# A change to a kernel

A Trainium2 kernel in raw Bass. Each change is traced through the code before it is run; then its result is given, and at the end why.

## The inputs

From the reference program:

~~~python
D_MODEL = 1024
BATCH = 1
SEQ = 1024
DEPTH = 1
D_LRU = 1024
LRU_HEADS = 16
LRU_BW = D_LRU // LRU_HEADS
RG_C = 8.0
CONV_K = 4
D_SSD = 1024
SSD_HEAD_DIM = 64
SSD_HEADS = D_SSD // SSD_HEAD_DIM
SSD_GROUPS = 4
SSD_STATE = 128
SSD_CHUNK = 128
SSD_CONV_DIM = D_SSD + 2 * SSD_GROUPS * SSD_STATE
D_MIX = D_LRU + D_SSD
IN_COLS = 2 * D_LRU + D_SSD + SSD_CONV_DIM + SSD_HEADS
MOE_GROUPS = 4
EXPERTS_PER_GROUP = 8
N_EXPERTS = MOE_GROUPS * EXPERTS_PER_GROUP
TOP_K = 2
D_EXPERT = 512
MOE_BLOCK = 128
EPS = 1e-6
kernel_name = "hybrid_rglru_ssd_hmoe_trunk"
~~~

The reference program's inputs, by name, type and shape:

~~~text
x: float32 [1, 1024, 1024]
norm_mix: float32 [1, 1024]
w_in: float32 [1, 1024, 5136]
lru_conv_w: float32 [1, 4, 1024]
lru_conv_b: float32 [1, 1024]
lru_wa: float32 [1, 16, 64, 64]
lru_ba: float32 [1, 16, 64]
lru_wx: float32 [1, 16, 64, 64]
lru_bx: float32 [1, 16, 64]
lru_lambda: float32 [1, 1024]
lru_norm: float32 [1, 1024]
ssd_conv_w: float32 [1, 4, 2048]
ssd_conv_b: float32 [1, 2048]
ssd_dt_bias: float32 [1, 16]
ssd_a_log: float32 [1, 16]
ssd_d: float32 [1, 16]
ssd_norm: float32 [1, 1024]
w_out: float32 [1, 2048, 1024]
norm_ffn: float32 [1, 1024]
w_coarse: float32 [1, 1024, 4]
b_coarse: float32 [1, 4]
w_fine: float32 [1, 4, 1024, 8]
b_fine: float32 [1, 4, 8]
w_gate: float32 [1, 32, 1024, 512]
w_up: float32 [1, 32, 1024, 512]
w_down: float32 [1, 32, 512, 1024]
final_norm: float32 [1024]
~~~

## The kernel

This version passes the check below. Parts that the changes do not touch are left out, as marked.

~~~python
from contextlib import ExitStack
import numpy as np
import concourse.bass as bass
from concourse import mybir
F32 = mybir.dt.float32
F32R = mybir.dt.float32r
I32 = mybir.dt.int32
ALU = mybir.AluOpType
ACT = mybir.ActivationFunctionType
AX_X = mybir.AxisListType.X
P = 128
D = 1024
SEQ = 1024
KT = D // P
# ... lines 15 to 21 left out
DE = 512
EPS = 1e-6
DT_COL = 5 * D
# ... lines 25 to 33 stand in the diff
NP, NF, NQ = len(PAIRS), 7, 3
TILES = [("dt", 0)] + [("xbc", j) for j in EARLY]
Z_FIRST, Z_LAST = KT - 2, KT - 1
for _i in range(KT):
    TILES += [("u", _i)] + [("z", Z_FIRST)] * (_i == 0) + [("g", _i)]
TILES += [("z", Z_LAST)]
AT = {tile: 2 * n for n, tile in enumerate(TILES)}
N_GR = 2 * (1 + 5 * KT)
N_RING = 2 * len(TILES)
FIRST_LATE = AT["u", 0]
W_ORDER = [q * KT + k for q in range(2) for k in LRU_ORDER]
# ... lines 45 to 64 left out
    def link(self, ins):
        ins.then_inc(self.sem, 1)
        self.done += 1
        self.eng.wait_ge(self.sem, self.done if self.turn is None else self.turn + self.done)
# ... lines 69 to 73 left out
def link(eng, ins, sem, value):
    ins.then_inc(sem, 1)
    eng.wait_ge(sem, value)
# ... lines 77 to 87 left out
def build(nc, a):
    with ExitStack() as ctx:
# ... lines 90 to 101 left out
        def pair(b):
            return ps[:, b:b + 2, :].rearrange("p b n -> p (b n)")
# ... lines 104 to 123 left out
        XBB = hold(mixer, "XBB", [P, KT, SEQ])
        XH = hold(mixer, "XH", [P, KT, SEQ], F32R)
        XL = hold(mixer, "XL", [P, KT, SEQ], F32R)
        T = hold(mixer, "T", [P, 8 * D])
        raw = hold(mixer, "raw", [P, RAW, GR])
        GH = hold(mixer, "GH", [P, SPL, GR], F32R)
        GL = hold(mixer, "GL", [P, SPL, GR], F32R)
        M = hold(mixer, "M", [P, 6784])
# ... lines 132 to 149 left out
        HRT = [area(1024 * s, D) for s in (0, 1, 3, 2, 4, 5, 6, 7)]
        area = area_of(M)
        TR, AA, TI, A2 = (area(1024 * k, D) for k in range(4))
        HRR = [area(4096 + 1024 * k, D) for k in range(2)]
# ... lines 154 to 161 left out
        sv = {n: XBB[:, 5, 136 * k:136 * (k + 1)] for k, n in
# ... lines 163 to 172 left out
        YLH = hold(second, "YLH", [P, KT, SEQ], F32R)
# ... lines 174 to 180 left out
        RAWX = hold(pairing, "RAWX", [P, 2, GR])
        GXH = hold(pairing, "GXH", [P, GR], F32R)
        GXL = hold(pairing, "GXL", [P, GR], F32R)
        hold(pairing, "over_x1", [P, 3 * KT * SEQ])
        T1H, T1L, T2H, T2L = (hold(pairing, n, [P, KT // 2, 512], F32R)[:, :, :]
                              for n in ("T1H", "T1L", "T2H", "T2L"))
        hold(pairing, "over_raw", [P, (RAW + 2 * SPL) * GR])
        T4H, T4L = (hold(pairing, n, [P, KT // 2, 512], F32R)[:, :, :] for n in ("T4H", "T4L"))
# ... lines 189 to 195 left out
        F12 = XBB[:, 0:2, :].rearrange("p a n -> p (a n)").rearrange("p (k n) -> p k n", n=512)
        k4 = lambda t: t.rearrange("p (k n) -> p k n", n=512)
        F11, F22, F21 = k4(T[:, 2048:4096]), k4(T[:, 6144:8192]), k4(M[:, 2048:4096])
# ... lines 199 to 207 stand in the diff
        F_NAMES = ("a11", "s1", "a12", "s3", "s4", "s2", "a22")
        iota, rowid1 = cst[:, 0:P], cst[:, P:P + 16]
        falling, above = cst[:, P + 16:P + 24], cst[:, P + 24:2 * P + 24]
# ... lines 211 to 239 left out
        vr_ready, vt_mm, acs_mm, row_mm, sp_arg, sp_exp, dt_ready, scr_out = sems(
            "vr_ready", "vt_mm", "acs_mm", "row_mm", "sp_arg", "sp_exp", "dt_ready", "scr_out")
        g_in = [sem(f"g_in{k}") for k in range(RAW)]
        g_lo, g_used = sems("g_lo", "g_used")
        tap_x, cv_x, silu_x = sems("tap_x", "cv_x", "silu_x")
        z_act, z_out, tap_u, u_ready, wblk_in, gt_mm, gate_act = sems(
            "z_act", "z_out", "tap_u", "u_ready", "wblk_in", "gt_mm", "gate_act")
        a2_act, m2_ready, sq_act, lru_done, g_act, lru_g, hr_out, sq_l, accl = sems(
# ... lines 248 to 251 left out
        w_sum, w_hi, w_lo, w_mm = sems("w_sum", "w_hi", "w_lo", "w_mm")
        f_sum, f_hi, f_ready, f_from = xn_ready, xh_ready, xl_ready, TT
# ... lines 254 to 256 left out
        xp_mm, ts_mm, st_mm, yo_mm, y_mm = sems("xp_mm", "ts_mm", "st_mm", "yo_mm", "y_mm")
# ... lines 258 to 261 left out
        hrt_in = [None] + [sem(f"hrt_in{p}") for p in range(1, KT - 1)]
        z_in = sems("z_in0", "z_in1", "z_in2")
        BY_ACT, hi_act, hi_from = range(2, 1 + KT), sq_act, KT
        ylh_act, yll_done, yz, sqs, accs, ysh_act, ysl_done = sems(
# ... lines 266 to 337 left out
        def param(name, i):
            return pv[:, PV[name] + i:PV[name] + i + 1]
        def xb(j):
            return XBX[:, j, :] if j < KT else XBB[:, j - KT, :]
        def chunk_of(c):
# ... lines 343 to 351 stand in the diff
            CONV_BANK[j1], CONV_BANK[j2] = (4, 6) if p % 2 else (2, 0)
        conv_bank = lambda j: CONV_BANK[j]
        pair_banks = lambda p: (4, 5, 6, 7) if p % 2 else (2, 3, 0, 1)
        z_stage = lambda q: XBB[:, 2 + q, :]
        def w_source(p, f):
            sources = {"a11": R11, "a12": R12, "s3": R21, "s4": R12, "a22": R22}
            return SQ[:, :] if f in ("s1", "s2") else w_raw(p, sources[f])
        @block.sync
        def _(sp):
            def x_tile(t):
                sp.dma_start(xall[:, t, :], a["x"][t]).then_inc(x_in[t], 16)
            def granule(at):
                if at < N_RING:
                    name, i = TILES[at // 2]
                    part = at % 2
                    if (name, i) == ("u", 0):
                        part = 1 - part
                    row = {"dt": 0, "z": 1 + 5 * i, "u": 2 + 5 * i, "g": 5 + 5 * i,
                           "xbc": 3 + 5 * (i // 2) + i % 2}[name] * 2 + part
                    source = a["win"][row]
                else:
                    source = a["wout"][at - N_RING]
                sp.dma_start(raw[:, at % RAW, :], source).then_inc(g_in[at % RAW], 16)
            def after(at):
                if at + RAW < N_RING + N_W:
                    sp.wait_ge(g_lo, at + 1)
# ... lines 378 to 407 left out
            def pair_load(p, n):
                q, k = {R11: (0, 0), R21: (1, 0), R22: (1, 1), R12: (0, 1)}[n]
                j = PAIRS[p][q]
                row = 1 + 5 * j if p < NZ else 3 + 5 * (j // 2) + j % 2
                sp.dma_start(w_raw(p, n), a["win"][row * 2 + k]).then_inc(w_in[p % 2], 16)
            def z_store(p):
                for q in range(2):
                    sp.wait_ge(z_act, 2 * p + q + 1)
                    sp.dma_start(z_d[2 * p + q], z_stage(q)).then_inc(z_out, 16)
            def pair_loads(p):
                if p >= 2:
                    sp.wait_ge(w_lo, NF * (p - 1))
                    pair_load(p, R11)
                    pair_load(p, R21)
                sp.wait_ge(w_lo, NF * (p - 1) + F_NAMES.index("a12") + 1)
                pair_load(p, R22)
                sp.wait_ge(w_lo, NF * (p - 1) + F_NAMES.index("s3") + 1)
                pair_load(p, R12)
            blocks(0)
            pair_load(0, R11)
# ... lines 428 to 439 stand in the diff
            pair_loads(3)
            sp.wait_ge(sp_exp, 5)
# ... lines 442 to 445 left out
            pair_loads(4)
            z_store(2)
# ... lines 448 to 457 stand in the diff
            sp.wait_ge(w_lo, NF * NP)
            for n in range(2, RAW):
                granule(FIRST_LATE + n)
            sp.wait_ge(scr_out, 32)
            sp.wait_ge(w_mm, NF * NP)
            decay_rows(0)
            for at in range(FIRST_LATE, first_next):
# ... lines 465 to 472 left out
            for i in range(KT):
# ... lines 474 to 484 left out
                if i >= 1:
                    sp.wait_ge(lru_g, i)
                    sp.dma_start(hr_d[i - 1], HRR[(i - 1) % 2]).then_inc(hr_out, 16)
                after(at + 1)
                after(at + 2)
                if i == 0:
                    sp.wait_ge(z_act, Z_FIRST + 1)
                    sp.dma_start(z_d[Z_FIRST], TI).then_inc(z_out, 16)
                    after(at + 3)
                    after(at + 4)
            def lru_rows(p):
                sp.dma_start(HRT[p], hr_d[LRU_ORDER[p]]).then_inc(hrt_in[p], 16)
# ... lines 497 to 510 left out
            sp.wait_ge(lru_g, 8)
# ... lines 512 to 598 left out
            for t in range(N_EARLY, TT):
                sp.wait_ge(o_ready, ORDER.index(t) + 1)
# ... lines 601 to 604 left out
        def _(pe):
            def granule_mms(at, bank, halves, swapped=False):
                q, w = at % 2, at % SPL
                ks = range(KT // 2)
                pe.wait_ge(g_lo, at + 1)
                for k in ks:
                    col = slice(k * P, (k + 1) * P)
                    kk = (1 - q if swapped else q) * (KT // 2) + k
                    for n, (wp, x) in enumerate(((GH, XH), (GH, XL), (GL, XH))):
                        for h in halves:
                            mm = pe.matmul(ps[:, bank + h, :], wp[:, w, col],
                                           x[:, kk, h * 512:(h + 1) * 512],
                                           start=(q == 0 and k == 0 and n == 0),
                                           stop=(q == 1 and k == KT // 2 - 1 and n == 2))
                return mm
            def dt_mms(q, bank, half, ks=range(KT // 2)):
                pe.wait_ge(g_lo, q + 1)
# ... lines 622 to 629 left out
            def first_mms(q, bank, half):
                pe.wait_ge(g_lo, 2 + q + 1)
# ... lines 632 to 640 left out
            def project(tile, bank):
                for q in range(2):
                    granule_mms(AT[tile] + q, bank, (0, 1)).then_inc(g_used, 1)
# ... lines 644 to 668 left out
            pe.wait_ge(xl_ready, TT)
            for q in range(2):
                dt_mms(q, 7, 1).then_inc(g_used, 1)
# ... lines 672 to 679 stand in the diff
                        mm = pe.matmul(ps[:, 4, c * NH:(c + 1) * NH], VR[:, chunk_of(c)], FOLD,
                                       start=True, stop=True)
                    mm.then_inc(vt_mm, 1)
                if j >= 1:
                    project(("xbc", j), conv_bank(j))
            def decay_sums():
                pe.wait_ge(more_in, 32)
                pe.wait_ge(sp_arg, 2)
                pe.wait_ge(z_act, 1)
                pe.matmul(ps[:, 3, 0:NS], tri[:, :], sv["s"][:, 0:NS], start=True, stop=True)
                pe.matmul(ps[:, 3, NS:2 * NS], ones[:, :], sv["s"][:, 0:NS], start=True,
                          stop=True).then_inc(acs_mm, 1)
            def decay_turns():
                pe.wait_ge(sp_arg, 3)
                pe.wait_ge(z_act, 2)
# ... lines 695 to 698 left out
            def pair_product(p, n, bank, x, start):
                hi, lo = GW[(NF * p + n) % NQ]
                pe.wait_ge(w_lo, NF * p + n + 1)
# ... lines 702 to 709 left out
            def pair_read(p, q):
                if p < NZ:
                    pe.wait_ge(z_act, 2 * p + q + 1)
                else:
# ... lines 714 to 725 stand in the diff
                    pe.wait_ge(f_ready, f_from + 1)
                elif p == 2:
                    pe.wait_ge(sp_exp, 3)
                pair_product(p, 1, b12, (T1H, T1L), True)
# ... lines 730 to 742 stand in the diff
                pair_product(p, 4, b12, XF[1][1], False)
                if p == 1:
# ... lines 745 to 750 stand in the diff
            for p in range(NP):
                pair_project(p)
            def turn_chunk(c):
                if c == 0:
# ... lines 755 to 762 stand in the diff
                    pe.wait_ge(yt_done, c)
                for k in range(KT):
# ... lines 765 to 775 left out
            def states(c):
# ... lines 777 to 786 left out
                if c >= 1:
# ... lines 788 to 792 left out
                    mm.then_inc(yo_mm, 1)
            def gates(i):
                pe.wait_ge(u_ready, i + 1)
# ... lines 796 to 809 left out
            def gate_project(i):
                tile, bank = ("g", i), X_BANK
                granule_mms(AT[tile], bank, (0, 1)).then_inc(g_used, 1)
                gates(i)
                granule_mms(AT[tile] + 1, bank, (0, 1)).then_inc(g_used, 1)
# ... lines 815 to 823 left out
            def half_project(tile, q, bank):
                granule_mms(AT[tile] + q, bank, (0, 1)).then_inc(g_used, 1)
# ... lines 826 to 837 stand in the diff
                    half_project(("g", i), 1, X_BANK)
                else:
                    pe.wait_ge(gate_act, 2 * i)
                    half_project(("u", i), 0, Y_BANK)
                    turn_chunk(i)
                    half_project(("u", i), 1, Y_BANK)
                    states(i)
                    pe.wait_ge(g_act, i)
                    half_project(("g", i), 0, X_BANK)
                    gates(i)
                    half_project(("g", i), 1, X_BANK)
# ... lines 849 to 877 left out
            for n in range(3 * KT):
                k, group = n % KT, n // KT
                at = W_ORDER.index(n) if group == 2 else n
                pe.wait_ge(g_lo, N_RING + at + 1)
# ... lines 882 to 896 left out
                for t in order:
                    if n == 0 and t == 4:
                        pe.wait_ge(z_act, 8)
# ... lines 900 to 913 left out
                if k < KT - 1:
                    mm.then_inc(g_used, 1)
            def last_quarter(t, q):
                for k in (2 * q, 2 * q + 1):
                    if t == 0:
                        pe.wait_ge(g_lo, N_RING + W_ORDER.index(3 * KT + k) + 1)
# ... lines 920 to 1083 left out
            def token_sum(t):
# ... lines 1085 to 1087 left out
                if n == 2:
                    pe.wait_ge(o_ready, ORDER.index(BY_PE[0]) + 1)
# ... lines 1090 to 1100 left out
        def _(act):
# ... lines 1102 to 1104 left out
            def squares(t):
# ... lines 1106 to 1108 left out
                act.activation(stat[:, 1, t:t + 1], stat[:, 0, t:t + 1], ACT.Sqrt,
                               bias=eps[:, 0:1], scale=1.0 / D).then_inc(dev_ready, 1)
# ... lines 1111 to 1119 left out
            act.wait_ge(g_used, 2)
# ... lines 1121 to 1124 left out
            def first_tap(j):
                link(act, act.activation(xb(j), pair(conv_bank(j)), ACT.Identity,
                                         bias=param("ssd_cb", j),
                                         scale=param("ssd_cw", 48 + j)), tap_x, X_NTH[j])
            def silu_tile(j):
                act.wait_ge(cv_x, X_NTH[j])
                act.activation(xb(j), xb(j), ACT.Silu).then_inc(silu_x, 1)
            def conv_first(j):
                act.wait_ge(g_used, AT["xbc", j] + 2)
                first_tap(j)
# ... lines 1135 to 1137 left out
            def pair_out(p, q):
# ... lines 1139 to 1144 left out
                act.activation(z_stage(q), pair(pair_banks(p)[2 * q]), ACT.Silu).then_inc(z_act, 1)
# ... lines 1146 to 1148 left out
            def form_hi(out, source, count):
                act.wait_ge(f_sum, f_from + count)
                act.activation(out, source, ACT.Copy).then_inc(f_hi, 1)
            def weight_hi(p, n):
                f, at = F_NAMES[n], NF * p + n
                if f in SUMS:
                    act.wait_ge(w_sum, 5 * p + SUMS.index(f) + 1)
                else:
                    act.wait_ge(w_in[p % 2], 64 * (p // 2 + 1))
                if at >= NQ:
                    act.wait_ge(w_mm, at + 1 - NQ)
                elif at in GW_SLOT:
                    act.wait_ge(g_used, FIRST_LATE - SPL + GW_SLOT.index(at) + 1)
                act.activation(GW[at % NQ][0], w_source(p, f), ACT.Copy).then_inc(w_hi, 1)
            def pair_copy(p, m):
                act.wait_ge(w_mm, NF * p + (1, 2, 4)[m])
                if p >= 1:
                    act.wait_ge(p_sum, sum_base + 4 * p)
                act.activation((E1, E5, E7)[m][:, :], ps[:, pair_banks(p)[m], :], ACT.Copy
                               ).then_inc(p_copy, 1)
# ... lines 1169 to 1197 stand in the diff
                if PAIRS[p - 1] == (10, 11):
                    act.wait_ge(z_out, 16 * 2 * NZ)
                elif PAIRS[p - 1] == (12, 13):
# ... lines 1201 to 1203 left out
                weight_hi(p, 3)
                if p == 2:
                    act.wait_ge(row_mm, 1)
                    act.activation(EA, pair(0)[0:NH, :], ACT.Exp).then_inc(sp_exp, 1)
                    link(act, act.activation(ACS, pair(0)[0:NH, :], ACT.Copy), sp_exp, 5)
# ... lines 1209 to 1217 left out
                if p == 1:
                    act.wait_ge(sp_arg, 4)
                    link(act, act.activation(colv[:, 2, :, :].rearrange("p c h -> p (c h)"),
                                             sv["p"][:, 0:NS], ACT.Exp), sp_exp, 2)
                    act.activation(decb.rearrange("p c h -> p (c h)"), ps[:, 3, NS:2 * NS],
                                   ACT.Exp).then_inc(sp_exp, 1)
# ... lines 1224 to 1230 left out
            def z_tile(i, bank, scans):
                act.wait_ge(g_used, AT["z", i] + 2)
                wait(act, lru_done, scans)
                act.activation(TI, pair(bank), ACT.Silu).then_inc(z_act, 1)
            def square_lru(i):
                act.wait_ge(lru_g, i + 1)
                act.activation(AA, HRR[i % 2], ACT.Square).then_inc(sq_l, 1)
            def decay_half(c, q):
                act.wait_ge(l_in[q], 16 * (c + 1))
                for j in range(KT):
                    h = KT * q + j
                    ins = act.activation(LQ[q][:, j, :], LQ[q][:, j, :], ACT.Relu, scale=-1.0,
                                         bias=colv[:, 0, c, h:h + 1])
                st.link(ins)
                act.activation(LQ[q], LQ[q], ACT.Exp, scale=-1.0).then_inc(e_ready, 1)
# ... lines 1246 to 1251 stand in the diff
                lo, hi = slice(0, HD), slice(HD, P)
                act.wait_ge(gt_mm, 2 * i + 1)
                act.activation(TR[lo, :], pair(6)[lo, :], ACT.Tanh, bias=prep[lo, 0, one],
                               scale=0.5)
                act.wait_ge(gt_mm, 2 * i + 2)
                link(act, act.activation(TR[hi, :], pair(Y_BANK)[hi, :], ACT.Tanh,
                                         bias=prep[hi, 0, one], scale=0.5), gate_act, 2 * i + 1)
                if i == 0:
                    act.wait_ge(z_out, 16 * (Z_FIRST + 1))
                act.activation(TI[lo, :], pair(6)[hi, :], ACT.Tanh, bias=prep[hi, 1, one],
                               scale=0.5)
                link(act, act.activation(TI[hi, :], pair(Y_BANK)[lo, :], ACT.Tanh,
                                         bias=prep[lo, 4, one], scale=0.5), gate_act, 2 * i + 2)
                wait(act, accl, i)
                st.link(act.activation(AA, TR, ACT.Exp, bias=prep[:, 2, one],
                                       scale=prep[:, 2, one]))
# ... lines 1268 to 1287 stand in the diff
                act.activation(BT.rearrange("p g n -> p (g n)"), ps[:, 6, :], ACT.Copy
                               ).then_inc(bt_ready, 1)
# ... lines 1290 to 1302 stand in the diff
                    lru_tap(i)
                decay_half(i, 1)
# ... lines 1305 to 1307 left out
            for i in range(Z_LAST, KT):
                lru_tap(i)
                square_lru(i - 1)
                if i < KT - 1:
                    turned_b(i)
# ... lines 1313 to 1319 stand in the diff
            weigh_lru(2)
            def deviation(part, bank, count):
                act.wait_ge(ss_mm, count)
                act.activation(stat[:, 3, part], ps[:, bank, 0:TT], ACT.Sqrt, bias=eps[:, 0:1],
                               scale=1.0 / D).then_inc(devo, 1)
            def high_half(n):
                at = N_RING + n
                act.wait_ge(g_in[at % RAW], 16 * (at // RAW + 1))
                if n < SPL:
                    act.wait_ge(g_used, N_RING + n + 1 - SPL)
                elif (n - SPL) % KT == KT - 1:
                    act.wait_ge(pass_mm, n - SPL + 1)
                else:
                    act.wait_ge(g_used, N_RING + (n - SPL) // KT * (KT - 1) + (n - SPL) % KT + 1)
                act.activation(GH[:, n % SPL, :], raw[:, at % RAW, :], ACT.Copy
                               ).then_inc(hi_act, 1)
# ... lines 1336 to 1341 stand in the diff
                act.activation(ACCS if k == 0 else ZB[k % 3] if k < KT - 1 else TI,
                               XBX[:, k, :], ACT.Square).then_inc(sqs, 1)
                if k == 0:
# ... lines 1345 to 1354 stand in the diff
                wait(act, lg_mm, t)
                act.activation(H2T[:, 4 * half:4 * half + 4, :], s3(ps[:, 4 + half, :]),
                               ACT.Copy).then_inc(x2t1 if half else x2t0, 1)
            for t in range(TT):
# ... lines 1359 to 1362 left out
                link(act, act.activation(stat[:, 1, t:t + 1], stat[:, 0, t:t + 1], ACT.Sqrt,
                                         bias=eps[:, 0:1], scale=1.0 / D), dev_ready,
                     TT + t + 1)
                turned_x2(t, 1)
            def to_hi(j, b, at, slot):
# ... lines 1368 to 1370 left out
                act.activation(WH[slot % HL], ring[j], ACT.Copy).then_inc(hi_made, 1)
# ... lines 1372 to 1376 left out
            def rows_hi(b):
                act.wait_ge(xb_mm, b + 1)
                act.activation(XTH[:, :], pair(2), ACT.Copy).then_inc(xt_hi, 1)
            def hidden_hi(b):
                act.wait_ge(hidt_mm, b + 1)
                act.activation(HTH[:, :], ps[:, 4, :], ACT.Copy).then_inc(ht_hi, 1)
            def rows_out(b, used):
                act.wait_ge(ch_used, used)
                wait(act, y_out, b * 16)
                act.activation(YB[:, :], pair(5), ACT.Copy).then_inc(yb_act, 1)
            act.wait_ge(last_mm, TT)
            for buf in range(2):
                act.activation(s3(XBS[buf]), ones[:, :].unsqueeze(1).to_broadcast([P, KT, P]),
                               ACT.Copy, scale=0.0).then_inc(xb_zero, 1)
# ... lines 1391 to 1398 left out
            act.activation(XTH[:, 0:512], ps[:, 2, :], ACT.Copy).then_inc(half_hi, 1)
            act.wait_ge(xb_mm, 1)
            act.activation(XTH[:, 512:1024], ps[:, 3, :], ACT.Copy).then_inc(xt_hi, 1)
# ... lines 1402 to 1439 left out
            for n, t in enumerate(BY_PE):
                for k in range(2):
                    act.activation(DIAG[:, 2 * n + k, :], ident[:, :], ACT.Copy,
                                   scale=wts[:, k, t:t + 1]).then_inc(diag_act, 1)
            act.wait_ge(ch_used, at + 4 * KD)
            act.wait_ge(y_out, last * 16)
            act.activation(YB[:, :], pair(5), ACT.Copy).then_inc(diag_act, 1)
            for t in ORDER:
                if t in BY_PE:
                    act.wait_ge(sum_mm, sum_from + BY_PE.index(t) + 1)
                    rows = pair(PE_BANK[t])
                else:
                    act.wait_ge(x3_ready, ON_DVE.index(t) + 1)
                    rows = X2[:, t, :] if t < TT else ROW_X
                st.link(act.activation(FSQ, rows, ACT.Square, accum_out=stat[:, 4, t:t + 1]))
                act.activation(stat[:, 5, t:t + 1], stat[:, 4, t:t + 1], ACT.Sqrt,
                               bias=eps[:, 0:1], scale=1.0 / D).then_inc(dev3, 1)
        @block.vector
        def _(dve):
# ... lines 1459 to 1475 left out
            for t in range(TT + 2):
                if t < TT:
# ... lines 1478 to 1483 left out
                    dve.scalar_tensor_tensor(xn[t % 3], xall[:, t, :], stat[:, 2, t:t + 1],
                                             pair(6), ALU.mult, ALU.mult).then_inc(xn_ready, 1)
# ... lines 1486 to 1504 left out
            def conv_taps(acc, bank, w, done, count):
                for back in (1, 2, 3):
                    ins = dve.scalar_tensor_tensor(
                        acc[:, back:], pair(bank)[:, 0:SEQ - back], w(3 - back), acc[:, back:],
                        ALU.mult, ALU.add)
                    if back < 3:
                        st.link(ins)
                    else:
                        link(dve, ins, done, count)
            def conv_tile(j):
                dve.wait_ge(tap_x, X_NTH[j])
                conv_taps(xb(j), conv_bank(j), lambda k: param("ssd_cw", 2 * KT * k + j), cv_x,
                          X_NTH[j])
# ... lines 1518 to 1520 left out
            def form_lo(out, source, hi, count):
                dve.wait_ge(f_hi, f_from + count)
                dve.tensor_tensor(out, source, hi.bitcast(F32), ALU.subtract).then_inc(f_ready, 1)
            def pair_sums(p):
                _, b12, b21, b22 = pair_banks(p)
                dve.wait_ge(w_mm, NF * p + 6)
# ... lines 1527 to 1534 left out
                dve.wait_ge(w_mm, NF * p + 7)
                link(dve, dve.tensor_tensor(ps[:, b21, :], ps[:, b21, :], E1[:, :],
                                            ALU.add), p_sum, sum_base + 4 * p + 4)
            whole(F12, 0, 1)
            whole(F11, 0, 0)
            link(dve, dve.tensor_tensor(F11, F12, F11, ALU.subtract), f_sum, f_from + 1)
            whole(F22, 1, 1)
            st.link(dve.tensor_tensor(F12, F22, F12, ALU.subtract))
# ... lines 1543 to 1554 stand in the diff
                th(sv["v"][:, 0:NS]), th(ps[:, 4, 0:NS]),
# ... lines 1556 to 1566 stand in the diff
                th(sv["s"][:, 0:NS]), th(dt), -1.0,
                hrow[:, 1, :].unsqueeze(1).to_broadcast([P, TT, NH]), ALU.mult, ALU.mult),
                sp_arg, 2)
            st.link(dve.tensor_scalar(prep[:, 3, :], sv["out"][:, lam], 4.0, None, ALU.mult))
            st.link(dve.tensor_scalar(prep[:, 2, :], sv["out"][:, lam], -4.0, None, ALU.mult))
# ... lines 1572 to 1576 left out
            link(dve, dve.tensor_copy(by_half(colv[:, 0, :, :]), by_head(ps[:, 3, 0:NS])),
                 sp_arg, 3)
            link(dve, dve.tensor_tensor(by_head(sv["p"][:, 0:NS]), by_head(ps[:, 3, NS:2 * NS]),
                                        by_half(colv[:, 0, :, :]), ALU.subtract), sp_arg, 4)
            dve.wait_ge(sp_exp, 2)
            link(dve, dve.tensor_tensor(colv[:, 2, :, :], colv[:, 2, :, :], th(dt), ALU.mult),
                 dt_ready, 1)
            for p in range(1, NP):
                pair_sums(p)
                for j in PAIRS[p] if p >= NZ else ():
                    conv_tile(j)
            y_of = lambda c: XBX[:, :, chunk_of(c)]
            def combine(c, bank):
# ... lines 1590 to 1592 left out
                if c == 0:
                    link(dve, dve.tensor_tensor(y, s3(pair(bank)), y, ALU.add), yt_done, 1)
                    return
                link(dve, dve.tensor_tensor(EAB, s3(pair(bank)), EAB, ALU.add), yt_done, c + 1)
                link(dve, dve.tensor_tensor(y, EAB, y, ALU.add), comb, c)
            def lru_scale(i):
# ... lines 1599 to 1607 stand in the diff
                hr = HRR[i % 2]
                link(dve, dve.tensor_tensor_scan(hr, AA, TI, 0.0, ALU.mult, ALU.add),
                     lru_done, i + 1)
                dve.wait_ge(g_act, i + 1)
# ... lines 1612 to 1617 stand in the diff
                return table.unsqueeze(2).to_broadcast([P, NH, HD])
            def chunk_tables(c):
                dve.wait_ge(xp_mm, c + 1)
                wait(dve, y_mm, c)
                xt = s3(pair(4), HD)
                dve.tensor_tensor(s3(XDT, HD), xt, per_head(colv[:, 1, c, :]), ALU.mult
                                  ).then_inc(xdt_ready, 1)
                if c < TT - 1:
                    wait(dve, st_mm, c)
                    dve.tensor_tensor(s3(XW, HD), xt, per_head(colv[:, 2, c, :]), ALU.mult
# ... lines 1628 to 1638 left out
            def state(c):
                if c >= 1:
                    dve.wait_ge(yo_mm, c)
# ... lines 1642 to 1652 left out
            def weigh_lru(p):
                k = LRU_ORDER[p]
                dve.wait_ge(ylh_act, p + 1)
                if p == 0:
                    dve.wait_ge(yo_mm, 7)
                if p == KT - 1:
                    dve.wait_ge(ss_mm, 1)
                dve.scalar_tensor_tensor(YLL[p], HRT[p] if k < KT - 2 else HRR[k % 2],
                                         param("lru_norm", k), YLH[:, p, :].bitcast(F32),
                                         ALU.mult, ALU.subtract).then_inc(yll_done, 1)
            dve.wait_ge(more_in, 32)
            dve.wait_ge(wblk_in, 64)
            for q, n in enumerate((1, 4)):
# ... lines 1666 to 1672 stand in the diff
                    lru_taps(i)
                    chunk_tables(i)
# ... lines 1675 to 1680 stand in the diff
                    lru_taps(i)
                state(i)
                chunk_decays(i)
            if Z_LAST:
                combine(Z_LAST - 1, 4)
                lru_scan(Z_LAST - 1)
            for i in range(Z_LAST, KT):
                lru_taps(i)
# ... lines 1689 to 1698 stand in the diff
                    dve.wait_ge(z_in[k % 3], 16 * (k // 3 + 1))
                else:
                    dve.wait_ge(z_act, 8)
# ... lines 1702 to 1704 left out
            weigh_lru(2)
            times_z(0)
            weigh_lru(3)
# ... lines 1708 to 2016 left out
        def _(pool):
            st = Steps(pool, pool_step)
            one = ones[:, 0:1]
            def split(at):
                n = W_ORDER[at - N_RING] if at >= N_RING else None
                r = at % RAW
                hi, lo = (g[:, at % SPL, :] for g in (GH, GL))
                pool.wait_ge(g_in[r], 16 * (at // RAW + 1))
                if n is None:
                    if at in (2, 3):
                        hi, lo = XG[:, 2 * (at - 2), :], XG[:, 2 * (at - 2) + 1, :]
                    elif FIRST_LATE <= at < FIRST_LATE + SPL:
                        last = max(o for o in range(NF * NP) if o % NQ == GW_SLOT[at % SPL])
                        pool.wait_ge(w_mm, last + 1)
                    elif at >= 4:
                        pool.wait_ge(g_used, at - 3 if at < 6 else at + 1 - SPL)
                elif n >= 3 * KT:
                    pool.wait_ge(pass_mm, 2 * TT)
                    hi, lo = (LW[:, q, n - 3 * KT, :] for q in range(2))
                else:
                    n = n if n >= 2 * KT else at - N_RING
                    hi, lo = (g[:, n % SPL, :] for g in (GH, GL))
                    if n < SPL:
                        pool.wait_ge(g_used, N_RING + n + 1 - SPL)
                    elif (n - SPL) % KT == KT - 1:
                        pool.wait_ge(pass_mm, n - SPL + 1)
                    else:
                        pool.wait_ge(g_used, N_RING + (n - SPL) // KT * (KT - 1)
                                     + (n - SPL) % KT + 1)
                if n in BY_ACT:
                    pool.wait_ge(hi_act, hi_from + BY_ACT.index(n) + 1)
                else:
                    st.link(pool.tensor_tensor(hi, raw[:, r, :], one.to_broadcast([P, GR]),
                                               ALU.mult))
                if at < 2:
                    pool.tensor_tensor(s3(hi)[:, :, HD:HD + NH], s3(raw[:, r, :])[:, :, 0:NH],
                                       s3(hi)[:, :, 0:NH].bitcast(F32), ALU.subtract
                                       ).then_inc(g_lo, 1)
                    return
                pool.tensor_tensor(lo, raw[:, r, :], hi.bitcast(F32), ALU.subtract
                                   ).then_inc(g_lo, 1)
# ... lines 2058 to 2074 left out
            def weight_lo(p, n):
                hi, lo = GW[(NF * p + n) % NQ]
                pool.wait_ge(w_hi, NF * p + n + 1)
                pool.tensor_tensor(lo, w_source(p, F_NAMES[n]), hi.bitcast(F32), ALU.subtract
                                   ).then_inc(w_lo, 1)
            def pair_weights(p):
                r = [w_raw(p, n) for n in range(4)]
                pool.wait_ge(w_in[p % 2], 64 * (p // 2 + 1))
                wait(pool, w_lo, NF * p)
# ... lines 2084 to 2087 left out
                pool.wait_ge(w_lo, NF * p + 2)
                weight_sum(p, SQ[:, :], SQ[:, :], r[R11], ALU.subtract, 3)
                weight_lo(p, 2)
                pool.wait_ge(w_lo, NF * p + 3)
# ... lines 2092 to 2096 left out
            for p in range(NP):
                pair_weights(p)
            for at in range(FIRST_LATE, first_next):
                split(at)
            pool.wait_ge(dt_ready, 1)
            for i in range(KT):
                at = AT["u", i] + 2
                ahead = 3 if i == 0 else 1
                for n in range(ahead):
                    split(at + n)
                skip_term(i)
# ... lines 2108 to 2116 stand in the diff
                if 0 < k < KT:
                    add_squares(ACCS, ZB[k % 3] if k < KT - 1 else TI, False, sqs, accs, k, k + 1)
# ... lines 2119 to 2122 left out
            def gather(b, buf, turned):
                wait(pool, xb_mm, turned)
                index = idx_g[:, buf:buf + 1]
                if isinstance(b, int) and b == 0:
                    index = tab_i[:, 1, 0:1]
# ... lines 2128 to 2204 left out
            for n, t in enumerate(ORDER):
# ... lines 2206 to 2208 left out
                rows, index = ((X2[:, t, :], idx_t[:, t:t + 1]) if t < TT
# ... lines 2210 to 2272 left out
~~~

## The check

Each version is built for the chip and then run in the instruction-level simulator with its race detector on. The run must end, and the outputs must be finite and agree with the reference within bounds. A version can fail by a data race, a semaphore race, a deadlock, NaN or inf, wrong values, a read of memory that it has not written, or a refusal by the build. The simulator fills memory that was never written with NaN and refuses most reads of bytes that still belong to an earlier tile. The race detector takes semaphore waits and drains, with what follows from them, as order. Queue order serves between TensorE's matmuls and transposes, except in the row-tile case below; on another engine it does not order a compute instruction's write after an earlier compute instruction's read, whatever the distance. It also counts as data races, when nothing orders them, two engines on one PSUM bank and 32-partition quadrant, reads included; two matmuls from different row tiles of one tiling mode into one bank and quadrant; and two Pool instructions in which different Q7 cores both read or both write the same 16 partitions, the cores being counted from each operand's start partition. A wait on an engine's compute instruction covers its earlier compute instructions. Most reads of SBUF or PSUM bytes last written under another tensor's name are refused, padding included.

## Change 1, to the kernel above

~~~diff
--- before.py
+++ after.py
@@ -25,9 +25,9 @@
 GR = KT * P // 2
 RAW, SPL = 4, 2
 LRU_ORDER = [6, 0, 1, 2, 3, 4, 5, 7]
-EARLY = (0, 1, 2, 3)
+EARLY = (0, 1)
 Z_PAIRS = [(0, 1), (2, 3), (4, 5)]
-X_PAIRS = [(4, 5), (8, 9), (10, 11), (12, 13), (14, 15), (6, 7)]
+X_PAIRS = [(2, 3), (4, 5), (8, 9), (10, 11), (12, 13), (14, 15), (6, 7)]
 PAIRS, NZ = Z_PAIRS + X_PAIRS, len(Z_PAIRS)
 X_SEQ = list(EARLY) + [j for pair in X_PAIRS for j in pair]
 X_NTH = {j: n + 1 for n, j in enumerate(X_SEQ)}
@@ -199,9 +199,9 @@
         half = KT // 2
         x_part = lambda t, k, h: t[:, half * k:half * (k + 1), 512 * h:512 * (h + 1)]
         XF = [[(x_part(XH, k, h), x_part(XL, k, h)) for h in range(2)] for k in range(2)]
-        GW = [(GH[:, 0, :], GL[:, 0, :]), (GXH[:, :], GXL[:, :]), (GH[:, 1, :], GL[:, 1, :])]
-        GW_SLOT = (0, 2)
-        W_RING = [RAWX[:, 0, :], RAWX[:, 1, :]] + [raw[:, n, :] for n in (2, 3, 0, 1)]
+        GW = [(GXH[:, :], GXL[:, :]), (GH[:, 0, :], GL[:, 0, :]), (GH[:, 1, :], GL[:, 1, :])]
+        GW_SLOT = (1, 2)
+        W_RING = [RAWX[:, 0, :], RAWX[:, 1, :]] + [raw[:, n, :] for n in range(RAW)]
         w_raw = lambda p, n: W_RING[(4 * p + n) % len(W_RING)]
         R11, R21, R22, R12 = range(4)
         SUMS = ("s1", "s3", "s2", "s4")
@@ -343,9 +343,8 @@
             return slice(c * P, (c + 1) * P)
         s3 = lambda t, n=P: t.rearrange("p (a n) -> p a n", n=n)
         X_BANK, Y_BANK = 0, 2
-        u_bank = lambda i: Y_BANK if i else 4
         first_next = AT["u", 0] + 2
-        CONV_BANK = {0: 5, 1: 2, 2: 0, 3: 6}
+        CONV_BANK = {0: 5, 1: 0}
         for p, (j1, j2) in enumerate(PAIRS):
             if p < NZ:
                 continue
@@ -428,12 +427,12 @@
             pair_load(0, R21)
             for at in range(FIRST_LATE - RAW):
                 after(at)
-            for at, (p, n) in ((6, (0, R22)), (7, (0, R12)), (8, (1, R11)), (9, (1, R21))):
-                sp.wait_ge(g_lo, at + 1)
-                pair_load(p, n)
             sp.wait_ge(xl_ready, TT)
             for n, t in enumerate(XF[0][1]):
                 sp.dma_start(corner_d[n], t.bitcast(F32)).then_inc(corner_out, 16)
+            for at, (p, n) in ((2, (1, R11)), (3, (1, R21)), (4, (0, R22)), (5, (0, R12))):
+                sp.wait_ge(g_lo, at + 1)
+                pair_load(p, n)
             for p in range(1, 3):
                 pair_loads(p)
             z_store(0)
@@ -448,10 +447,9 @@
             for p in range(5, NP - 1):
                 pair_loads(p)
             pair_loads(NP - 1)
-            sp.wait_ge(w_lo, NF * (NP - 1) + F_NAMES.index("a12") + 1)
-            granule(FIRST_LATE)
-            sp.wait_ge(w_lo, NF * (NP - 1) + F_NAMES.index("s3") + 1)
-            granule(FIRST_LATE + 1)
+            sp.wait_ge(w_lo, NF * (NP - 1))
+            for n in range(2):
+                granule(FIRST_LATE + n)
             sp.wait_ge(w_mm, NF * (NP - 1) + F_NAMES.index("s3") + 1)
             for n, t in enumerate(XF[0][1]):
                 sp.dma_start(t.bitcast(F32), corner_d[n]).then_inc(corner_in, 16)
@@ -672,8 +670,6 @@
             for q in range(2):
                 first_mms(q, 6, 1).then_inc(g_used, 1)
             for j in EARLY:
-                if j == 3:
-                    pe.wait_ge(cv_x, X_NTH[0])
                 if j == 1:
                     pe.wait_ge(vr_ready, 1)
                     for c in range(TT):
@@ -714,12 +710,10 @@
                     pe.wait_ge(cv_x, X_NTH[PAIRS[p][q]])
             def pair_project(p):
                 b11, b12, b21, b22 = pair_banks(p)
-                if p == 0:
-                    pe.wait_ge(cv_x, X_NTH[1])
-                elif p == 1:
+                if p == 1:
                     pe.wait_ge(sp_arg, 1)
                     pe.wait_ge(cv_x, X_NTH[0])
-                else:
+                elif p >= 2:
                     pair_read(p - 2, 0)
                 pair_product(p, 0, b11, XF[0][0], True)
                 if p == 0:
@@ -730,13 +724,11 @@
                 pe.wait_ge(p_copy, copy_from + 3 * p + 1)
                 pair_product(p, 2, b11, XF[1][0], False)
                 if p == 0:
-                    pe.wait_ge(cv_x, X_NTH[2])
-                    pe.wait_ge(f_ready, f_from + 4)
+                    pe.wait_ge(cv_x, X_NTH[1])
+                    pe.wait_ge(f_ready, f_from + 3)
                 elif p == 2:
                     pe.wait_ge(sp_exp, 5)
-                if p == 1:
-                    pe.wait_ge(cv_x, X_NTH[3])
-                elif p >= 2:
+                if p >= 2:
                     pair_read(p - 2, 1)
                 pair_product(p, 3, b21, XF[0][1], True)
                 pe.wait_ge(p_copy, copy_from + 3 * p + 2)
@@ -745,6 +737,8 @@
                     decay_sums()
                 pair_product(p, 5, b22, (T2H, T2L), True)
                 pe.wait_ge(p_copy, copy_from + 3 * p + 3)
+                if p == 0:
+                    pe.wait_ge(f_ready, f_from + 4)
                 pair_product(p, 6, b21, (T4H, T4L), False)
                 if p == 1:
                     decay_turns()
@@ -755,8 +749,6 @@
                     pe.wait_ge(sp_exp, 5)
                     pe.wait_ge(dt_ready, 1)
                     pe.wait_ge(silu_x, 16)
-                    pe.wait_ge(u_ready, 1)
-                    pe.wait_ge(z_act, Z_FIRST + 1)
                 else:
                     pe.wait_ge(gate_act, 2 * c)
                     wait(pe, yo_used, c - 1)
@@ -826,12 +818,13 @@
             def step(i):
                 if i == 0:
                     pair_read(NP - 2, 0)
-                    granule_mms(AT["u", i], 4, (0, 1), True).then_inc(g_used, 1)
+                    granule_mms(AT["u", i], Y_BANK, (0, 1), True).then_inc(g_used, 1)
                     pe.wait_ge(corner_in, corner_from + 32)
-                    granule_mms(AT["u", i] + 1, 4, (0, 1), True).then_inc(g_used, 1)
+                    granule_mms(AT["u", i] + 1, Y_BANK, (0, 1), True).then_inc(g_used, 1)
                     pair_read(NP - 2, 1)
-                    project(("z", Z_FIRST), 6)
+                    project(("z", Z_FIRST), X_BANK)
                     turn_chunk(i)
+                    pe.wait_ge(z_act, Z_FIRST + 1)
                     half_project(("g", i), 0, X_BANK)
                     states(i)
                     gates(i)
@@ -1169,29 +1162,24 @@
             form_hi(T1H, F11, 1)
             conv_first(0)
             form_hi(T2H, F22, 2)
+            weight_hi(0, 0)
             silu_tile(0)
-            act.wait_ge(g_used, 4)
-            form_hi(T4H, F21, 3)
-            conv_first(1)
-            silu_tile(1)
-            conv_first(2)
-            act.wait_ge(sp_arg, 1)
-            link(act, act.activation(sv["e"], sv["nab"], ACT.Exp), sp_exp, 1)
-            silu_tile(2)
-            weight_hi(0, 0)
             weight_hi(0, 1)
             act.wait_ge(corner_out, corner_from + 32)
             form_hi(XF[0][1][0], F12, 2)
             weight_hi(0, 2)
-            conv_first(3)
+            conv_first(1)
+            form_hi(T4H, F21, 3)
             pair_copy(0, 0)
             weight_hi(0, 3)
             pair_copy(0, 1)
             weight_hi(0, 4)
+            silu_tile(1)
+            act.wait_ge(sp_arg, 1)
+            link(act, act.activation(sv["e"], sv["nab"], ACT.Exp), sp_exp, 1)
             weight_hi(0, 5)
             pair_copy(0, 2)
             weight_hi(0, 6)
-            silu_tile(3)
             for n in range(NQ):
                 weight_hi(1, n)
             for p in range(1, NP):
@@ -1246,6 +1234,16 @@
             def decay_exp(c):
                 for q in range(2):
                     decay_half(c, q)
+            def weigh_lru(p):
+                k = LRU_ORDER[p]
+                if k < KT - 2:
+                    act.wait_ge(hrt_in[p], 16)
+                else:
+                    act.wait_ge(lru_g, k + 1)
+                if p == 0:
+                    act.wait_ge(yo_mm, 7)
+                act.activation(YLH[:, p, :], HRT[p] if k < KT - 2 else HRR[k % 2], ACT.Copy,
+                               scale=param("lru_norm", k)).then_inc(ylh_act, 1)
             def lru_gates(i):
                 one = slice(i, i + 1)
                 wait(act, lru_g, i)
@@ -1268,20 +1266,12 @@
                 st.link(act.activation(TR, TR, ACT.Tanh, bias=prep[:, 3, one],
                                        scale=prep[:, 3, one]))
                 link(act, act.activation(A2, AA, ACT.Square), a2_act, i + 1)
+                if i == KT - 1:
+                    weigh_lru(0)
                 act.wait_ge(m2_ready, i + 1)
                 act.activation(A2, A2, ACT.Sqrt, bias=eps[:, 1:2]).then_inc(sq_act, 1)
                 act.wait_ge(g_used, AT["g", i] + 2)
                 act.activation(TR, pair(X_BANK), ACT.Gelu_apprx_tanh).then_inc(g_act, 1)
-            def weigh_lru(p):
-                k = LRU_ORDER[p]
-                if k < KT - 2:
-                    act.wait_ge(hrt_in[p], 16)
-                else:
-                    act.wait_ge(lru_g, k + 1)
-                if p == 0:
-                    act.wait_ge(yo_mm, 7)
-                act.activation(YLH[:, p, :], HRT[p] if k < KT - 2 else HRR[k % 2], ACT.Copy,
-                               scale=param("lru_norm", k)).then_inc(ylh_act, 1)
             def turned_b(i):
                 act.wait_ge(ts_mm, i + 1)
                 wait(act, st_mm, i)
@@ -1290,13 +1280,13 @@
             def lru_tap(i):
                 act.wait_ge(g_used, AT["u", i] + 2)
                 wait(act, hr_out, 16 * (i - 1))
-                act.activation(HRR[i % 2], pair(u_bank(i)), ACT.Identity,
+                act.activation(HRR[i % 2], pair(Y_BANK), ACT.Identity,
                                bias=param("lru_cb", i), scale=param("lru_cw", 24 + i)
                                ).then_inc(tap_u, 1)
             for i in range(Z_LAST):
                 if i == 0:
                     lru_tap(i)
-                    z_tile(Z_FIRST, 6, 0)
+                    z_tile(Z_FIRST, X_BANK, 0)
                 turned_b(i)
                 decay_half(i, 0)
                 if i >= 1:
@@ -1313,7 +1303,6 @@
                 decay_exp(i)
                 lru_gates(i)
                 if i == KT - 1:
-                    weigh_lru(0)
                     weigh_lru(1)
                 z_tile(i, 4, i + 1)
             square_lru(KT - 1)
@@ -1336,6 +1325,8 @@
             deviation(slice(0, TT), 7, 1)
             weigh_lru(3)
             for k in range(KT):
+                if k == KT - 3:
+                    high_half(KT - 1)
                 act.wait_ge(yz, k + 1)
                 if k == 0:
                     act.wait_ge(yll_done, 1)
@@ -1345,10 +1336,12 @@
                     act.wait_ge(g_used, N_RING)
                 act.activation(YSH[:, k, :], XBX[:, k, :], ACT.Copy,
                                scale=param("ssd_norm", k)).then_inc(ysh_act, 1)
+                if k < KT - 3:
+                    high_half(k + 2)
+                elif k == KT - 2:
+                    high_half(KT)
                 if k + 4 < KT:
                     weigh_lru(k + 4)
-                if k + 1 in BY_ACT:
-                    high_half(k + 1)
             deviation(slice(TT, 2 * TT), 0, 2)
             def turned_x2(t, half):
                 act.wait_ge(tr1_mm if half else tr0_mm, t + 1)
@@ -1543,12 +1536,13 @@
             link(dve, dve.tensor_tensor(F22, F22, F11, ALU.subtract), f_sum, f_from + 2)
             form_lo(T1L, F11, T1H, 1)
             conv_tile(0)
+            form_lo(T2L, F22, T2H, 2)
             dve.wait_ge(g_used, 4)
             whole(F21, 1, 0)
             link(dve, dve.tensor_tensor(F21, F21, F22, ALU.subtract), f_sum, f_from + 3)
-            form_lo(T2L, F22, T2H, 2)
+            form_lo(XF[0][1][1], F12, XF[0][1][0], 3)
             conv_tile(1)
-            form_lo(T4L, F21, T4H, 3)
+            form_lo(T4L, F21, T4H, 4)
             dve.wait_ge(vt_mm, 1)
             dve.wait_ge(more_in, 32)
             st.link(dve.tensor_tensor(
@@ -1556,11 +1550,8 @@
                 hrow[:, 0, :].unsqueeze(1).to_broadcast([P, TT, NH]), ALU.add))
             link(dve, dve.scalar_tensor_tensor(sv["nab"], sv["v"], -1.0, sv["v"],
                                                ALU.mult, ALU.min), sp_arg, 1)
-            conv_tile(2)
             dve.wait_ge(sp_exp, 1)
             softplus_head(*(sv[n] for n in ("v", "e", "s", "s2", "p", "out")))
-            form_lo(XF[0][1][1], F12, XF[0][1][0], 4)
-            conv_tile(3)
             softplus_tail(*(sv[n] for n in ("v", "e", "s", "s2", "p", "out")))
             dt = sv["out"][:, 0:NS]
             link(dve, dve.scalar_tensor_tensor(
@@ -1599,9 +1590,10 @@
                 dve.wait_ge(a2_act, i + 1)
                 link(dve, dve.scalar_tensor_tensor(A2, A2, 1.0, TR, ALU.add, ALU.mult),
                      m2_ready, i + 1)
-            def lru_input(i):
+            def lru_start(i):
                 hr = HRR[i % 2]
                 st.link(dve.scalar_tensor_tensor(TI, TI, 1.0, hr, ALU.add, ALU.mult))
+            def lru_input(i):
                 dve.wait_ge(sq_act, i + 1)
                 st.link(dve.scalar_tensor_tensor(TI, TI, 0.5, A2, ALU.mult, ALU.mult))
             def lru_run(i):
@@ -1612,6 +1604,7 @@
                 link(dve, dve.tensor_tensor(hr, hr, TR, ALU.mult), lru_g, i + 1)
             def lru_scan(i):
                 lru_scale(i)
+                lru_start(i)
                 lru_input(i)
                 lru_run(i)
             def per_head(table):
@@ -1666,7 +1659,7 @@
                 st.link(dve.tensor_scalar(prep[:, n, :], bx[:, q, :], 0.5, None, ALU.mult))
             def lru_taps(i):
                 dve.wait_ge(tap_u, i + 1)
-                conv_taps(HRR[i % 2], u_bank(i), lambda k: param("lru_cw", KT * k + i), u_ready,
+                conv_taps(HRR[i % 2], Y_BANK, lambda k: param("lru_cw", KT * k + i), u_ready,
                           i + 1)
             for i in range(Z_LAST):
                 if i == 0:
@@ -1675,6 +1668,7 @@
                 else:
                     lru_scale(i - 1)
                     combine(i - 1, 4)
+                    lru_start(i - 1)
                     lru_input(i - 1)
                     chunk_tables(i)
                     lru_run(i - 1)
@@ -1689,10 +1683,12 @@
                 chunk_tables(i)
                 chunk_decays(i)
                 state(i)
-                lru_scan(i)
-                if i == KT - 1:
-                    weigh_lru(0)
-                    weigh_lru(1)
+                lru_scale(i)
+                lru_start(i)
+                weigh_lru(0)
+                lru_input(i)
+                lru_run(i)
+                weigh_lru(1)
                 combine(i, X_BANK)
             def times_z(k):
                 if k < KT - 1:
@@ -2108,9 +2104,10 @@
                 split(at + ahead)
                 if i >= 1:
                     add_squares(ACCL, AA, i == 1, sq_l, accl, i)
-                for n in range(ahead + 1, 6 if i in (0, Z_LAST) else 4):
+                for n in range(ahead + 1, 6 if i == 0 else 5 if i == Z_LAST else 4):
                     split(at + n)
             add_squares(ACCL, AA, False, sq_l, accl, 8)
+            split(N_RING + 1)
             for m in range(2, N_W):
                 split(N_RING + m)
                 k = m - 2
~~~

### Trace

1. The hunks, in order.
- EARLY becomes (0, 1) and X_PAIRS gains (2, 3). NP goes from 9 to 10, NF*NP from 63 to 70, FIRST_LATE from 10 to 6, N_RING to 42.
- GW, GW_SLOT and W_RING are permuted.
- `u_bank` is gone; CONV_BANK is {0: 5, 1: 0}.
- sync: `pair_load` order and g_lo waits; the loads of granules FIRST_LATE and FIRST_LATE+1.
- PE: the early loop, `pair_project` waits (cv_x, f_ready), `turn_chunk(0)`, and `step(0)` on banks 2 and 0.
- ACT: order of form_hi, conv and weight_hi; `weigh_lru(0)` inside `lru_gates(7)`; `lru_tap` and `z_tile` banks; `high_half` places.
- DVE: form_lo order, conv_tile(2) and (3) removed, `lru_start` split out, `weigh_lru(0)` earlier.
- Pool: `split(N_RING + 1)` moves.

2. Raw ring. `(4p+n)%6` gives pair 0: X0, X1, raw0, raw1; pair 1: raw2, raw3, X0, X1. Granules 0..5 occupy raw 0,1,2,3,0,1. The new waits `at` = 2, 3, 4, 5 mean g_lo 3, 4, 5, 6, and load raw2, raw3, raw0, raw1, each after its last granule is split. Pair 2 R11 takes slot 2 (pair 0 R22) after w_lo 7; pair 2 R22 takes slot 4 (pair 1 R11) after w_lo 10. In general the former user is six items back, which those waits cover.

3. End of the ring. Pair 8 uses (32+n)%6 = 2,3,4,5, so its R22 and R12 are in raw2 and raw3; pair 9 uses X0, X1, raw0, raw1. Granule 6 goes to raw2 and 7 to raw3, after `sp.wait_ge(w_lo, NF * (NP - 1))` = 63, when pair 8 is consumed. Granules 8 and 9 go to raw0 and raw1 after w_lo 70. No overlap.

4. Split buffers. GW[0] is GXH/GXL, GW[1] is GH0, GW[2] is GH1. `weight_hi` at 1 waits g_used 6-2+0+1 = 5 and at 2 waits 6. Granule 4 is in GH0 and 5 in GH1, read by the matmuls that bring g_used to 5 and 6. GX at 0 has no such wait, but ACT has already passed `act.wait_ge(g_used, AT["xbc", j] + 2)` = 4, so the XG granules 2 and 3 are finished too. Late splits 6 and 7 wait w_mm 68 and 69, for o = 67 and 68. These are the last uses of those slots.

5. Does Pool's first `weight_sum` come too early? It follows w_in[0] = 64, which needs g_lo 6, hence only g_used 2; before, split 7 had implied g_used 6. It writes SQ, whose address is left out. XG is still read until g_used 4. DVE waits `dve.wait_ge(g_used, 4)` before it writes F21 in M[2048:4096]; F21 is live together with SQ, so SQ would be elsewhere. The printed lines show no overlap, though the address itself is not shown.

6. The quarter of x that is overwritten. XF[0][1] is rows 0..3 of XH and XL. Its last early reader is granule 4 (q = 0 of xbc1), g_used 5. ACT forms XF[0][1][0] after `weight_hi(0, 1)` (g_used 5) and corner_out. DVE writes the low part after f_hi 3, which follows. Granule 5 reads rows 4..7 only.

7. Form counts. f_sum: F11 1, F22 2 (F12 already done), F21 3. ACT increments f_hi for T1H 1, T2H 2, XF 3, T4H 4; `form_hi(T4H, F21, 3)` waits f_sum 3. DVE counts are 1, 2, 3, 4 in the same order. PE waits f_ready 3 before product 3 (the XF quarter) and 4 before product 6 (T4). T2 at product 5 is covered by 3.

8. Banks of pair 0 are 2, 3, 0, 1. Nothing early now uses 2 and 3 after the transposes, and PE has waited xl_ready TT. Product 3 writes bank 0, used by xbc1: `pe.wait_ge(cv_x, X_NTH[1])` = 2. Pair 1 uses 4..7: bank 4 (vt) is covered by sp_arg 1, and 5 and 6 (xbc0) by cv_x 1. Dropping the cv_x 4 wait matches xbc3 having left bank 6.

9. Is there a cycle in the opening? PE product 3 needs cv_x 2, so DVE conv_tile(1), so tap_x 2. ACT issues conv_first(1) after weight_hi(0,2), which waits w_in[0] 64 and g_used 6. DVE reaches conv_tile(1) after f_hi 3, made earlier on ACT. ACT's pair_copy(0,0) needs w_mm 1, weight_hi(0,3) w_mm 1, weight_hi(0,4) w_mm 2, weight_hi(0,5) w_mm 3. Product 2 needs w_lo 3 and the first copy, both ahead. ACT's sp_arg 1 wait needs DVE's T4L (f_hi 4, already made) and vt_mm, from PE's early loop. pair_copy(0,2) needs w_mm 4, and product 3 has its inputs. weight_hi(1,2) needs w_mm 7, hence f_ready 4. It closes.

10. Tiles 2 and 3 become pair 3, with banks (4,5,6,7), CONV_BANK 4 and 6. DVE's loop `for j in PAIRS[p] if p >= NZ` convolves them. X_NTH still runs 0, 1, 2, 3, ..., and silu_x still totals 16.

11. step(0). Pair 8 is even, so `pair_read(8, 0)` frees 2,3 for u0 and `pair_read(8, 1)` frees 0,1 for z6. turn_chunk(0) waits silu_x 16, which frees pair 9's banks 4..7. The removed u_ready and z_act waits guarded 4 and 6, now unused by u0 and z6. `pe.wait_ge(z_act, Z_FIRST + 1)` stands before the g matmuls in bank 0. Gates wait u_ready 1 before they overwrite 2,3. With u0 in bank 2, states(0) sits beside it as in steps i >= 1. The swapped part order still reads rows 4..7 before corner_in.

12. Recurrence. `lru_start` rewrites TI after `lru_scale`, whose a2_act wait covers ACT's TI writes; it only reads hr. At i = 7 ACT's `weigh_lru(0)` has k = 6, reads HRR[0], and waits lru_g 7 and yo_mm 7. DVE issued lru_run(6) earlier, and ACT gives gate_act 16, which PE awaits before states(7), ahead of its yo_mm 7 wait. DVE gives m2_ready 8 before it waits ylh_act 1; ACT gives ylh_act 1 before it waits m2_ready. No cycle. Tile 7 works in HRR[1]. The addresses of YLH and YLL are left out. weigh 0 and 1 already ran ahead of the z7 product, so they are not tied to XH or XL, and yo_mm 7 stays the direct guard.

13. high_half. k = 0..4 give n = 2..6, k = 5 gives 7 at its head, k = 6 gives 8: seven calls in the order of BY_ACT. Call n waits g_used N_RING+n-1, so pass n-2. At k = 0 pass 0 needs weigh 0, z_act 8 and split 42, all earlier. At k = 4 pass 4 needs ACT weigh 4 (at k = 0) and split of n = 4 (hi_act at k = 2). At k = 6 pass 6 needs weigh 6 (at k = 2) and n = 6 (at k = 4). DVE's later order is left out, but each ACT part stands ahead. Pool's split m waits the copy made at k = m-2, before the squares of that index.

14. Pool splits. At i = 0, n reaches 5: z,z,g,g,u1,u1. At i = 7, offsets 0..4 are g,g,z,z,N_RING; then ACCL term 8, then N_RING+1. Every index appears once. ACCL 8 needs square_lru(7), which depends on z7, split earlier. Pass 0 does not need N_RING+1.

15. Weighing. No certain fault appears on the printed lines. The riskiest new access is the overwrite of XF[0][1] so soon after the shortened early loop; `weight_hi(0, 1)` with its g_used 5 wait closes it. What remains open is the unseen placement of SQ, YLH and YLL. The forecast is a pass.

Verdict before the run: it passes the check (chance of passing: 82 in 100).

### Result

The version read memory that it had not written, or went out of bounds.

~~~text
RuntimeError: Attempt to read data for sbuf tensor T (id: 30) accessed memory that's potentially conflicting with
  - T2L (line 122, 
~~~

## Trying a fix

The message says that a read of `T` met bytes that now belong to `T2L`; it is cut after that name. In `pairing`, `over_x1` is followed by four tiles of 2048 words, as long together as `T`. The match of `T2L` with `T[:, 6144:8192]` is likely from this layout and fits the message; that range is `F22`. So `form_lo(T2L, F22, T2H, 2)` writes over its own source. The change put it before `link(dve, dve.tensor_tensor(F21, F21, F22, ALU.subtract), f_sum, f_from + 3)`, which still reads `F22`. The repair must put the low part behind this last reader, as form 2, before the forms counted 3 and 4. Moving one line back does that. The other in-place forms hold: `F11` is last read in forming `F22` and then by its own forms, and `F21` and `F12` have no later reader.

~~~diff
--- before.py
+++ after.py
@@ -1537,8 +1537,8 @@
             form_lo(T1L, F11, T1H, 1)
             conv_tile(0)
-            form_lo(T2L, F22, T2H, 2)
             dve.wait_ge(g_used, 4)
             whole(F21, 1, 0)
             link(dve, dve.tensor_tensor(F21, F21, F22, ALU.subtract), f_sum, f_from + 3)
+            form_lo(T2L, F22, T2H, 2)
             form_lo(XF[0][1][1], F12, XF[0][1][0], 3)
             conv_tile(1)
~~~

`F21` now takes `F22` under the name `T`, and only then does `T2L` replace it. The order of `f_ready` stays T1L, T2L, XF, T4L, so the waits of PE keep their meaning. `f_hi` 2 comes from ACT before any wait on `f_sum` 3, so no cycle arises. The remaining risk is a second fault that the first one hid, chiefly where `SQ`, `YLH` or `YLL` lie for the accesses moved earlier. Chance of passing: 76 in 100.

The patched version passed the check.

The run confirms that moving `form_lo(T2L, F22, T2H, 2)` behind the `F21` subtraction suffices; the version was not run on a chip. It cures the fault and gives up forming `T2L` before the `g_used` 4 wait. "The other in-place forms hold" wrongly takes in `F12`, whose low part goes to `XF[0][1][1]`, in `XL`. That `T2L` lies on `F22` rested on the left-out base of `pairing`. No hunk was tested alone.

## Why change 1 failed

The rule that decides the case is in the check: most reads of SBUF or PSUM bytes last written under another tensor's name are refused, and this read of `F22` by DVE is one of them. Before the change the printed order protected these lines. The linked subtraction stood above the form of the low part, so the last reader had finished first.

A chip would be harmed (not run). The subtraction would take the remainder for `F22`, so `T4H` and `T4L` would carry a wrong operand into product 6. No stale read brings back the old value: the Trainium skill's VectorE page measures that one intervening DVE op removes the stale read, and `whole(F21, 1, 0)`, whose body is left out but which likely is such an op, stands between.

The trace in hindsight. Step 7 went wrong. It recounted `f_hi` and `f_ready` and found "DVE counts are 1, 2, 3, 4 in the same order", which is true. It assumed that moving `form_lo` matters only through its counts. It never asked who still reads the source after the in-place write.

The printed sizes pointed to it. Adding up the `hold(pairing, ...)` lines puts `T1L` on `F11` too, if `over_x1` spans `XBB`, `XH` and `XL`. After `over_raw`, which matches `raw`, `GH` and `GL` (4096 words), `T4L` falls on `F21`. So the forms of `T1L`, `T2L` and `T4L` each destroy their source, and each needs a look at that source's later readers.

Step 15 also misplaced the risk. It named the overwrite of `XF[0][1]` as the riskiest access and left open just `SQ`, `YLH` and `YLL`, though the printed sizes pointed to `T2L` on `F22`, the base of `pairing` being left out. The patched version keeps the other hunks and passes, so together they do not fail this check.

To carry over. When a change moves a high/low split earlier, work out whether its output aliases its source, and list every later reader of the source under the old name before counting semaphores.
